# A change to a kernel

A Trainium2 kernel in raw Bass. Each change is traced through the code before it is run; then its result is given, and at the end why.

## The inputs

From the reference program:

~~~python
D_MODEL = 2048
BATCH = 1
SEQ = 256
DEPTH = 2
N_A = DEPTH // 2
N_B = DEPTH - N_A
DA_HEADS = 8
DA_HEAD_DIM = 128
DA_ROT = DA_HEAD_DIM // 4
DA_QKV = 3 * DA_HEADS * 2 * DA_HEAD_DIM
MLA_HEADS = 16
Q_LORA = 384
KV_LORA = 512
QK_NOPE = 128
QK_ROPE = 64
V_DIM = 128
D_FF = 4 * D_MODEL
ROPE_THETA = 500000.0
Q_BLOCK = 128
NORM_EPS = 1e-6
SUBLN_EPS = 1e-5
kernel_name = "yoco_diffattn_mla_hybrid"
_drawn_inputs = setup_inputs
def setup_inputs(seed: int = 0) -> dict:
    key = jax.random.key(seed)
    ks = jax.random.split(key, 24)
    f32 = jnp.float32
    def w(k, shape, fan_in):
        return jax.random.normal(k, shape, f32) * (fan_in ** -0.5)
    def gain(k, shape):
        return 1.0 + 0.02 * jax.random.normal(k, shape, f32)
    return {
        "x": jax.random.normal(ks[0], (BATCH, SEQ, D_MODEL), f32),
        "positions": jnp.broadcast_to(jnp.arange(SEQ, dtype=jnp.int32), (BATCH, SEQ)),
        "a_norm_g": gain(ks[1], (N_A, D_MODEL)),
        "a_w_qkv": w(ks[2], (N_A, D_MODEL, DA_QKV), D_MODEL),
        "a_lambda": 0.1 * jax.random.normal(ks[3], (N_A, 4, DA_HEAD_DIM), f32),
        "a_subln_g": gain(ks[4], (N_A, 2 * DA_HEAD_DIM)),
        "a_w_o": w(ks[5], (N_A, DA_HEADS * 2 * DA_HEAD_DIM, D_MODEL), DA_HEADS * 2 * DA_HEAD_DIM),
        "kv_in_norm_g": gain(ks[6], (D_MODEL,)),
        "w_dkv": w(ks[7], (D_MODEL, KV_LORA + QK_ROPE), D_MODEL),
        "kv_norm_g": gain(ks[8], (KV_LORA,)),
        "w_ukv": w(ks[9], (KV_LORA, MLA_HEADS * (QK_NOPE + V_DIM)), KV_LORA),
        "b_norm_g": gain(ks[10], (N_B, D_MODEL)),
        "b_w_dq": w(ks[11], (N_B, D_MODEL, Q_LORA), D_MODEL),
        "b_q_norm_g": gain(ks[12], (N_B, Q_LORA)),
        "b_w_uq": w(ks[13], (N_B, Q_LORA, MLA_HEADS * (QK_NOPE + QK_ROPE)), Q_LORA),
        "b_w_o": w(ks[14], (N_B, MLA_HEADS * V_DIM, D_MODEL), MLA_HEADS * V_DIM),
        "mlp_norm_g": gain(ks[15], (DEPTH, D_MODEL)),
        "w_up": w(ks[16], (DEPTH, D_MODEL, D_FF), D_MODEL),
        "w_down": w(ks[17], (DEPTH, D_FF, D_MODEL), D_FF),
        "final_norm_g": gain(ks[18], (D_MODEL,)),
    }
def setup_inputs(seed=0):
    import zlib
    import numpy as np
    out = dict(_drawn_inputs(seed))
    spreads = {}
    factors = {'a_subln_g': 4.101,
     'kv_in_norm_g': 8.0,
     'kv_norm_g': 8.0,
     'b_norm_g': 8.0,
     'b_q_norm_g': 8.0,
     'mlp_norm_g': 2.714,
     'final_norm_g': 2.868}
    for name, (base, spread) in spreads.items():
        noise = np.random.default_rng([zlib.crc32(name.encode()), seed]).standard_normal(out[name].shape)
        drawn = base * np.exp(spread * noise) if base else spread * noise
        out[name] = __import__('jax').numpy.asarray(drawn.astype(out[name].dtype))
    for name, factor in factors.items():
        out[name] = (out[name] * factor).astype(out[name].dtype)
    return out
~~~

## The kernel

This version passes the check below. Parts that the changes do not touch are left out, as marked.

~~~python
from contextlib import ExitStack
import concourse.bass as bass
import numpy as np
from concourse import mybir
F32 = mybir.dt.float32
F32R = mybir.dt.float32r
I32 = mybir.dt.int32
ALU = mybir.AluOpType
ACT = mybir.ActivationFunctionType
AX = mybir.AxisListType
P = 128
SEQ, D = 256, 2048
TT = SEQ // P
KC = D // P
NB = 512
DFF = 4 * D
DA_HEADS, DA_DIM, DA_ROT = 8, 128, 32
# ... lines 18 to 24 left out
KEYS = P + 2 * P
DA_PAIRS = DA_HEADS // 2
# ... lines 27 to 31 left out
B_QKV = 0
B_WO = B_QKV + 3 * DA_PAIRS
# ... lines 34 to 36 left out
B_MLA = B_RQ + 1
# ... lines 38 to 71 left out
def trunk(nc, x, positions, a_w_qkv, a_lambda, a_w_o, w_dkv, w_ukv, b_w_dq, b_w_uq, b_w_o, w_up, w_down,
# ... lines 73 to 81 left out
    with ExitStack() as ctx:
# ... lines 83 to 90 left out
        opB = sb("opB", [P, KC, 2, SEQ], F32R)
# ... lines 92 to 94 left out
        stage = sb("stage", [P, TT, NB])
# ... lines 96 to 98 left out
        q_first = sb("q_first", [P, 4, P])
# ... lines 100 to 105 left out
        prob = sb("prob", [P, 4, KEYS])
        attn = sb("attn", [P, 2, KEYS])
        attnT = sb("attnT", [P, 2, KEYS])
        attnT_hl = sb("attnT_hl", [P, 2, 2, KEYS], F32R)
        o_sb = sb("o_sb", [P, 2, TT, 2 * DA_DIM])
        up_sq = o_sb[:].rearrange("p a t n -> p (a t n)").rearrange("p (t n) -> p t n", t=TT)
        v_mla = o_sb[:].rearrange("p a t n -> p (a t n)").rearrange("p (t n) -> p t n", t=TT)
# ... lines 113 to 141 left out
        ors = sb("ors", [P, 4])
        q_hi, q_lo = (q_parts[:, i, :].rearrange("p (h t) -> p h t", h=4) for i in range(2))
        qr = v_hl[:, 0].rearrange("p t (h n) -> p (t h) n", h=2)
        rope_ab = [junk[:, i, :].rearrange("p (t h w) -> p t h w", t=TT, h=4) for i in range(2)]
        weightsT = [attnT, attn]
        k_hi, k_lo = k_parts[:, 0], k_parts[:, 1]
        kr_hi, kr_lo = attnT_hl[:, 0, 0, 0:SEQ], attnT_hl[:, 1, 0, 0:SEQ]
        latents = prob[:].rearrange("p m k -> p (m k)")[:, 0:TT * (ROPE + Q_LORA)].rearrange("p (t n) -> p t n", t=TT)
        g_low = stage[:].rearrange("p t n -> p (t n)")
        g_high = prob[:].rearrange("p m k -> p (m k)")[:, 0:D // 2]
# ... lines 152 to 157 stand in the diff
        trig = prob[:, 0, :].rearrange("p (s w) -> p s w", s=2)[:, :, 0:TT * 48].rearrange(
            "p s (t f) -> p s t f", t=TT)
        turns = prob[:, 1, :].rearrange("p (s w) -> p s w", s=2)[:, :, 0:TT * 48].rearrange(
            "p s (t f) -> p s t f", t=TT)
        turns_lo = prob[:, 2, :].rearrange("p (s w) -> p s w", s=2)[:, :, 0:TT * 48].rearrange(
            "p s (t f) -> p s t f", t=TT)
        turns_hi = sb("turns_hi", [P, 2, TT, 48], F32R)
        acc = [psum(f"acc{s}", [P, 2, NB]) for s in range(2)]
        sides = psum("side", [P, 4, NB])
        side = [sides[:, i, :] for i in range(4)]
# ... lines 168 to 202 left out
        roped = sem("roped")
        qkT_done = sem("qkT_done")
        qkT_ready = sem("qkT_ready")
        qkT_lo = sem("qkT_lo")
# ... lines 207 to 229 left out
        o_ready = [sem("o_ready0"), sem("o_ready1")]
        oT_done = sem("oT_done")
        opB_hi = sem("opB_hi")
        opB_lo = sem("opB_lo")
# ... lines 234 to 333 left out
        def _(pool):
# ... lines 335 to 348 left out
            def sub_norm(p):
                pool.wait_ge(oms_ready, p + 1)
                nc.gpsimd.tensor_tensor(ors[:], oms[:], neg_half[:], ALU.pow).then_inc(ors_ready, 1)
# ... lines 352 to 362 left out
        def _(pe):
            mm, tr = nc.tensor.matmul, nc.tensor.transpose
# ... lines 365 to 383 left out
            def two_halves(b, hf, s, op, first=False, last=False, uses=0):
                for t in range(TT):
                    for h in range(2):
                        pe.wait_ge(lo_ready, 8 * b + hf + h + 1)
                        for c in range(2):
                            start, end = first and h == 0 and c == 0, last and h == 1 and c == 1
# ... lines 390 to 396 left out
                            done = mm(o, a_lo, whi[:, place, :], start=False, stop=end)
                            if end and t == 0:
# ... lines 399 to 402 left out
            def block_tok(b, s, uses, buf, n=NB, ready=None, aside=None, urgent=False):
                for hf in range(8):
                    if ready:
                        ready(hf)
                    if urgent and hf in (0, 6):
                        two_halves(b, hf, s, chunks_of(buf, 2 * hf, 4), first=hf == 0, last=hf == 6, uses=uses)
                    elif not (urgent and hf in (1, 7)):
                        half_tok(b, hf, s, chunks_of(buf, 2 * hf), n, first=hf == 0, last=hf == 7, uses=uses)
                    if aside and hf in aside:
                        aside[hf]()
            def x_sum_squares():
                pe.wait_ge(x_sums, 5)
                for t in range(TT):
                    done = mm(side[3][:, t:t + 1], sum_sb[:, P * t:P * t + P], ones[:, 0:1], start=True, stop=True)
                done.then_inc(xstat, 1)
            def keep_busy(n):
                for _ in range(n):
                    mm(side[2][:, 0:P], junk[:, 0, 0:P], junk[:, 0, 0:P], start=True, stop=True)
# ... lines 421 to 444 left out
            def transpose_qk(i, b0):
                pe.wait_ge(roped, i + 1)
                for hh in range(4):
                    for t in range(TT):
                        done = tr(side[b0 + hh // 2][:, SEQ * (hh % 2) + P * t:SEQ * (hh % 2) + P * t + P],
                                  stage[:, t, P * hh:P * hh + P], ident[:])
                done.then_inc(qkT_done, 1)
# ... lines 452 to 458 stand in the diff
                    o = side[m][:, P:KEYS]
                    mm(o, q_hi[:, m, :], k_hi[:, m, :], start=True, stop=False)
                    mm(o, q_hi[:, m, :], k_lo[:, m, :], start=False, stop=False)
                    mm(o, q_lo[:, m, :], k_hi[:, m, :], start=False, stop=True).then_inc(scores_done, 1)
            def transpose_attn(heads_before, b0, masks):
                pe.wait_ge(masked, masks)
                for h in range(2):
                    pe.wait_ge(attn_ready, 2 * heads_before + 2 * h + 2)
# ... lines 467 to 476 stand in the diff
                    a_hi, a_lo = attnT_hl[:, 0, h, :], attnT_hl[:, 1, h, :]
                    for t, parts in enumerate((((0, 0),), ((P, 0), (2 * P, 1)))):
                        o = side[h][:, SEQ * t:SEQ * t + SEQ]
                        for k, (q0, kt) in enumerate(parts):
                            keys = slice(q0, q0 + P)
                            mm(o, a_hi[:, keys], v_hl[:, 0, kt, cols], start=k == 0, stop=False)
                            mm(o, a_hi[:, keys], v_hl[:, 1, kt, cols], start=False, stop=False)
                            done = mm(o, a_lo[:, keys], v_hl[:, 0, kt, cols], start=False, stop=k == len(parts) - 1)
                    done.then_inc(pv_done, 1)
            def transpose_o(p):
                for h in range(2):
# ... lines 488 to 494 stand in the diff
                return lambda hf: pe.wait_ge(xT_lo, 4 * (first + hf // 2) + 4)
            def qkv(p, first):
                b = B_QKV + 3 * p
                prev = None if first else p - 1
                if first:
                    first_chunks()
                    for hf in range(FIRST // 2, 6):
                        pe.wait_ge(xT_lo, 2 * hf + 2)
                        half_tok(b, hf, 0, chunks_of(opA, 2 * hf))
                    pe.wait_ge(xT_lo, KC)
                    two_halves(b, 6, 0, chunks_of(opA, 12, 4), last=True)
                else:
# ... lines 507 to 519 stand in the diff
                qkv(p, False)
            last = DA_PAIRS - 1
            block_tok(B_WO, 1, U_WO[1], opB, ready=lambda hf: pe.wait_ge(opB_lo, 2 * hf + 2), aside={
                2: lambda: transpose_attn(2 * last, 2, 4 * last + 4),
                3: lambda: da_values(last, 4 * last + 4),
                4: lambda: transpose_o(last)})
            def out_proj(b0, uses):
                for j in range(1, JB):
                    s = (j + 1) % 2
                    block_tok(b0 + j, s, uses[s] + j // 2, opB)
            out_proj(B_WO, U_WO)
            def last_block(b, s, uses, other_uses):
                for hf in range(4):
                    half_tok(b, hf, s, chunks_of(opB, 2 * hf), first=hf == 0, uses=uses, by_tile=hf == 0)
                def products(o, t, hf, cols, alone, end):
                    pe.wait_ge(lo_ready, 8 * b + hf + 1)
                    for c in range(2):
                        a_hi, a_lo = (opB[:, 2 * hf + c, i, P * t:P * t + P] for i in range(2))
# ... lines 538 to 540 left out
                        done = mm(o, a_lo, w_hi, start=False, stop=end and c == 1)
                    if end:
# ... lines 543 to 550 left out
            def mlp(l, v_in):
# ... lines 552 to 561 left out
                with pe.Fori(0, QUARTERS - 1) as q:
                    with pe.Fori(0, JB // 2) as i:
                        for k in range(2):
                            block_tok(B_MLP[l] + 2 * JB * q + JB + 2 * i + k, 1 - k, u[1 - k] + U_QUARTER * q + U_UP + i, opB,
# ... lines 566 to 568 left out
                for j in range(JB):
# ... lines 570 to 574 left out
                    block_tok(B_MLP[l] + 2 * JB * q + JB + j, s, u[s] + U_QUARTER * q + U_UP + j // 2, opB,
                              ready=hidden_ready(q))
            mlp(0, V_WO)
            def transpose_ckv():
                pe.wait_ge(ckv_ready, TT)
                for k in range(2):
                    for cc in range(2):
                        for t in range(TT):
                            col = P * (2 * k + cc)
                            done = tr(side[k][:, SEQ * cc + P * t:SEQ * cc + P * t + P], stage[:, t, col:col + P], ident[:])
# ... lines 585 to 587 left out
            def transpose_cq():
# ... lines 589 to 593 left out
                pe.wait_ge(roped, 2 * DA_PAIRS + 1)
# ... lines 595 to 613 left out
            def transpose_qr(g):
                pe.wait_ge(roped, 2 * DA_PAIRS + 2 + g)
# ... lines 616 to 621 left out
                done.then_inc(qkT_done, 1)
            def mla_scores(g, pr):
# ... lines 624 to 626 left out
                if g:
                    pe.wait_ge(opB_lo, 4 * DA_PAIRS + 2 * (g - 1) + pr + 1)
# ... lines 629 to 658 left out
            def mla_group(g):
                b, prev = B_MLA + g, g - 1
# ... lines 661 to 692 left out
            def heads_ready(hf):
                pe.wait_ge(opB_lo, 4 * DA_PAIRS + hf + 1)
# ... lines 695 to 707 left out
        def _(act):
# ... lines 709 to 734 left out
            def body(b, asides=None, kind=None, nxt=None, end=11):
                for hf in range(3, end):
                    if hf < 8:
                        split(b, hf, kind)
                    else:
                        split(b + 1, hf - 8, nxt)
                    if asides and hf in asides:
                        asides[hf]()
# ... lines 743 to 751 left out
            def x_hi(v, gain):
                act.wait_ge(x_turns, v - JB + 1)
                c = JB * (v % JB)
                if gain is None:
                    fn(opA[:, c:c + 4, 0, :], x_turned, ACT.Copy).then_inc(xT_hi, 4)
                    return
                for k in range(4):
                    fn(opA[:, c + k, 0, :], x_turned[:, k, :], ACT.Copy,
# ... lines 760 to 769 left out
            def x_first_chunk(c):
                fn(opA[:, c, 0, :], xT[:, c, :] if c else x0, ACT.Copy,
# ... lines 772 to 781 left out
            def first_split(c, done):
# ... lines 783 to 786 left out
                fn(whi[:, c, :], raw[:, c // 4, c % 4, :], ACT.Copy).then_inc(done, 1)
            act.dma_start(raw[:, 0, 0, :], W_QKV[:, 0, 0:NB]).then_inc(chunk_in[0], 16)
            act.wait_ge(const_ready, 1)
            fn(rope_a[:, 0, 0, 0:4], neg_half[:], ACT.Copy)
# ... lines 791 to 800 left out
            def drain_scaled(b, s, dst, scale, n=NB):
                act.wait_ge(bank0_done, b + 1)
                for t in range(TT):
                    if t:
                        used(b)
                    fn(dst(t), acc[s][:, t, 0:n], ACT.Copy, scale=scale(t)).then_inc(drained[s], 1)
            def drain_qkv(b, s, dst, i=None):
                act.wait_ge(rs_ready, 1)
                if i is not None and not (isinstance(i, int) and i == 0):
                    act.wait_ge(qkT_done, i)
                drain_scaled(b, s, lambda t: dst[:, t, :], lambda t: rs[:, 0, t:t + 1])
            def drain_v(b):
                act.wait_ge(bank0_done, b + 1)
                for t in range(TT):
                    if t:
                        used(b)
# ... lines 817 to 826 stand in the diff
                fn(k_hi, both(2), ACT.Copy).then_inc(qkT_ready, 1)
            def exps(maps_before, maps, banks, scale):
                for m in maps:
                    act.wait_ge(bias_ready, maps_before + m + 1)
                    for t, (c0, c1) in enumerate(((0, P), (P, KEYS))):
                        done = fn(prob[:, banks[m], c0:c1], prob[:, banks[m], c0:c1], ACT.Exp, scale=scale,
                                  bias=bias[:, banks[m], t:t + 1], accum_out=rowsum[:, banks[m], t:t + 1])
                    done.then_inc(exp_done, 1)
            def copy_attnT(heads_before, b0, dst):
                for h in range(2):
                    act.wait_ge(attnT_done, heads_before + h + 1)
                    fn(dst[:, h, :], side[b0 + h][:, 0:KEYS], ACT.Copy).then_inc(attnT_ready, 1)
            def o_squares(p):
                for h in range(2):
                    act.wait_ge(pv_done, 2 * p + h + 1)
                    for t in range(TT):
                        done = fn(junk[:, h, SEQ * t:SEQ * t + SEQ], side[h][:, SEQ * t:SEQ * t + SEQ], ACT.Square,
                                  accum_out=oss[:, 2 * h + t:2 * h + t + 1])
                done.then_inc(oss_ready, 1)
# ... lines 846 to 859 stand in the diff
                pv = None if first else p - 1
                def squares_after_x(c, i):
                    x_first(c)
                    x_first_squares(i)
                if first:
                    x_first(4)
# ... lines 866 to 873 left out
                    split(b + 1, 0)
                    x_first_squares(0)
                    split(b + 1, 1)
                else:
                    body(b, end=10)
                    drain_qkv(b, 0, stage, 2 * p)
# ... lines 880 to 900 stand in the diff
                drain_v(b + 2)
                split(b + 3, 2)
                exps(4 * p, (2, 3), (0, 1, 2, 3), DA_SCALE)
            qkv(0, True)
            act.wait_ge(gains_ready, 1)
            with act.Fori(1, DA_PAIRS) as p:
                qkv(p, False)
            last = DA_PAIRS - 1
# ... lines 909 to 915 stand in the diff
                    s = (j + 1) % 2
                    body(b0 + j, {6: lambda: x_hi(v0 + j - 1, gain)})
                    x_squares(v0 + j, s, uses[s] + j // 2 + 1)
            out_proj(B_WO, U_WO, V_WO, G_MLP[0])
            def mlp(l, v_in, v_out, nxt, squares_from):
                u = U_MLP[l]
                def hid_high(q, j):
                    act.wait_ge(sqT_done, JB * (QUARTERS * l + q) + j + 1)
                    fn(opB[:, 4 * j:4 * j + 4, 0, :], sqT, ACT.Copy).then_inc(hid_hi, 1)
                def drain_up(q, j):
                    used(B_MLP[l] + 2 * JB * q + j)
                    fn(up_sq, acc[(j + 1) % 2][:], ACT.Copy).then_inc(drained[(j + 1) % 2], 2)
                def up(q, first=None):
                    for j in range(JB):
                        body(B_MLP[l] + 2 * JB * q + j, {6: lambda: hid_high(q, j - 1)} if j else first)
                        drain_up(q, j)
                up(0, {6: lambda: x_hi(v_in + JB - 1, G_MLP[l])})
                with act.Fori(0, QUARTERS - 1) as q:
                    for j in range(JB):
                        body(B_MLP[l] + 2 * JB * q + JB + j, None if j else {6: lambda: hid_high(q, JB - 1)})
                    up(q + 1)
                q = QUARTERS - 1
                for j in range(JB):
                    s = (j + 1) % 2
                    asides = {} if j else {6: lambda: hid_high(q, JB - 1)}
                    if v_out is not None and j:
                        asides[6] = lambda: x_hi(v_out + j - 1, None)
# ... lines 943 to 945 left out
                    else:
                        body(B_MLP[l] + 2 * JB * q + JB + j, asides, nxt=nxt if j == JB - 1 else None)
# ... lines 948 to 959 left out
            def latent(k, b, s, dst, n, c0):
                act.wait_ge(rs_ready, 3)
                used(b)
                for t in range(TT):
                    fn(dst[:, t, 0:n], acc[s][:, t, 0:n], ACT.Copy, scale=rs[:, 2, t:t + 1]).then_inc(drained[s], 1)
# ... lines 965 to 970 left out
            def ckv_scaled():
                act.wait_ge(lat_rs, 1)
                for t in range(TT):
                    fn(stage[:, t, :], stage[:, t, :], ACT.Copy, scale=lrs[:, 0, t:t + 1]).then_inc(ckv_ready, 1)
            def latent_hi(buf, c0, n, bank, gain, done_at):
                act.wait_ge(latT_done, done_at)
                for c in range(n):
                    b, col = bank(c)
                    fn(buf[:, c0 + c, 0, :], b[:, col:col + SEQ], ACT.Copy,
# ... lines 980 to 986 left out
            fn(kr_hi, side[2][:, 0:SEQ], ACT.Copy).then_inc(krT_ready, 1)
            latent_hi(opA, 0, 3, lambda c: (side[3], SEQ * c) if c < 2 else (side[2], SEQ), G_Q, 3)
            def mla_keys(g):
# ... lines 990 to 993 left out
                fn(k_hi, keys, ACT.Copy).then_inc(k_ready, 1)
                fn(k_first[:], keys[:, :, 0:P], ACT.Copy).then_inc(k_ready, 1)
            def mla_queries(g):
                act.wait_ge(pe_halves, 8 * (B_MLA + g) + 4)
                queries = acc[0][:].rearrange("p b (h t) -> p (b h) t", h=2)
                fn(q_hi, queries[:, :, P:SEQ], ACT.Copy).then_inc(q_ready, 1)
                fn(q_first[:], queries[:, :, 0:P], ACT.Copy).then_inc(q_ready, 1)
            def mla_v(g):
                act.wait_ge(pe_halves, 8 * (B_MLA + g) + 8)
                fn(v_mla, acc[0][:], ACT.Copy).then_inc(drained[0], 2)
            def mla_qr(g):
                act.wait_ge(qkT_done, 2 * DA_PAIRS + g + 1)
                for k in range(2):
                    half = slice(ROPE * k, ROPE * k + ROPE)
                    fn(qr[half, k::2, :], side[2][half, :].rearrange("p (h t) -> p h t", h=2),
                       ACT.Copy).then_inc(qr_hi, 1)
# ... lines 1010 to 1017 left out
            def mla_weightsT(g, pr):
                for k in range(2):
                    act.wait_ge(attnT_done, DA_HEADS + 4 * g + 2 * pr + k + 1)
                    fn(weightsT[pr][:, k, :], side[2 * pr + k][:, 0:KEYS], ACT.Copy).then_inc(attnT_ready, 1)
            def mla_hi(g, pr):
                act.wait_ge(pv_done, DA_HEADS + 2 * g + pr + 1)
                c = 4 * g + 2 * pr
                fn(opB[:, c:c + 2, 0, :], side[3 * pr][:].rearrange("p (h t) -> p h t", h=2),
                   ACT.Copy).then_inc(opB_hi, 1)
            def mla_group(g, nxt):
                b, prev = B_MLA + g, g - 1
# ... lines 1029 to 1063 left out
            act.wait_ge(opB_lo, 4 * DA_PAIRS + MLA_PAIRS)
# ... lines 1065 to 1068 left out
            for t in range(TT):
# ... lines 1070 to 1072 left out
                fn(y, y, ACT.Copy, scale=rs[:, 4, t:t + 1]).then_inc(y2_ready, 1)
# ... lines 1074 to 1080 left out
        def _(dve):
            tt_, ts_, stt = nc.vector.tensor_tensor, nc.vector.tensor_scalar, nc.vector.scalar_tensor_tensor
# ... lines 1083 to 1100 left out
            def body(b, asides=None, kind=None, nxt=None, end=11):
                for hf in range(3, end):
                    if hf < 8:
                        split(b, hf, kind)
                    else:
                        split(b + 1, hf - 8, nxt)
                    if asides and hf in asides:
                        asides[hf]()
            def used(b):
                dve.wait_ge(pe_halves, 8 * b + 8)
            def turn(dest, src, tokens):
                for a in tokens:
                    for c in range(4):
                        rows, cols = (slice(32 * k, 32 * k + 32) for k in (a, c))
                        done = nc.vector.transpose(
                            dest[cols].rearrange("p f (t n) -> p f t n", t=TT)[:, :, :, rows],
                            src[rows].rearrange("p t (f n) -> p f t n", f=4)[:, :, :, cols])
                return done
# ... lines 1119 to 1124 left out
            def x_lo(v, gain):
                dve.wait_ge(x_turns, v - JB + 1)
                c = JB * (v % JB)
                if gain is None:
                    dve.wait_ge(xT_hi, 4 * v + 4)
                    tt_(opA[:, c:c + 4, 1, :], x_turned, opA[:, c:c + 4, 0, :].bitcast(F32),
                        ALU.subtract).then_inc(xT_lo, 4)
                    return
                for k in range(4):
                    dve.wait_ge(xT_hi, 4 * v + k + 1)
                    stt(out=opA[:, c + k, 1, :], in0=x_turned[:, k, :], scalar=gains[:, gain + c + k:gain + c + k + 1],
                        in1=opA[:, c + k, 0, :].bitcast(F32), op0=ALU.mult, op1=ALU.subtract).then_inc(xT_lo, 1)
# ... lines 1137 to 1139 left out
            def stream_stats(t, squared):
# ... lines 1141 to 1143 left out
                ts_(xms2[:, t, :], xms[:, t, :], 1.0 / D, EPS, ALU.mult, ALU.add).then_inc(xstat, 1)
# ... lines 1145 to 1152 left out
            def angles():
                dve.wait_ge(small_in, 48)
                tt_(lam_rows[:, 0:4:2, :], lam_rows[:, 0:4:2, :], lam_rows[:, 1:4:2, :], ALU.mult).then_inc(lam_step, 1)
# ... lines 1156 to 1180 left out
            def start_lambda():
                dve.wait_ge(lam_step, 3)
                tt_(lam_s[:, 4:5], lam_s[:, 3:4], lam_s[:, 2:3], ALU.subtract).then_inc(lam_step, 1)
                dve.wait_ge(lam_step, 4)
                ts_(lam_s[:, 5:6], lam_s[:, 4:5], LAM_INIT, None, ALU.subtract).then_inc(lam_step, 1)
                dve.wait_ge(tables_ready, 4)
            neg_lam = lam_s[:, 5:6]
            def other_gains():
                ts_(gains[:, G_SUB:G_END], gains[:, G_SUB:G_END], 1.0 - LAM_INIT, None, ALU.mult).then_inc(gains_ready, 1)
            def x_first_chunk(c):
                dve.wait_ge(xT_hi, c + 1)
                stt(out=opA[:, c, 1, :], in0=xT[:, c, :] if c else x0, scalar=gains[:, G_A + c:G_A + c + 1],
                    in1=opA[:, c, 0, :].bitcast(F32), op0=ALU.mult, op1=ALU.subtract).then_inc(xT_lo, 1)
# ... lines 1194 to 1196 left out
            def x_first_sum(i):
                quads = [xT[:, 4 * c:4 * c + 4, :].rearrange("p c t -> p (c t)") for c in (1, 2, 3, 0)]
                dve.wait_ge(xsq, 2 * i + 2)
                if i == 1:
                    tt_(sum_sb[:], quads[0], quads[1], ALU.add).then_inc(x_sums, 1)
                else:
                    dve.wait_ge(x_sums, i - 1)
                    tt_(sum_sb[:], sum_sb[:], quads[i], ALU.add).then_inc(x_sums, 1)
            def x_fold_sums():
                for k, n in enumerate((2 * SEQ, SEQ)):
                    dve.wait_ge(x_sums, 3 + k)
                    tt_(sum_sb[:, 0:n], sum_sb[:, 0:n], sum_sb[:, n:2 * n], ALU.add).then_inc(x_sums, 1)
            def first_stats():
                dve.wait_ge(xstat, 1)
                ts_(xms2[:, 0, :], side[3][:, 0:TT], 1.0 / D, EPS, ALU.mult, ALU.add).then_inc(xstat, 1)
            def first_split(c, ready, done):
                dve.wait_ge(ready, c // 2 + 1)
                tt_(wlo[:, c, :], raw[:, c // 4, c % 4, :], whi[:, c, :].bitcast(F32), ALU.subtract).then_inc(done, 1)
# ... lines 1215 to 1221 left out
            def rotate(view, cos, sin, heads, width, i, dest=None):
                h = width // 2
                def b(tab, c0, c1):
                    return tab[:, :, c0:c1].unsqueeze(2).to_broadcast([P, TT, heads, c1 - c0])
# ... lines 1226 to 1229 left out
                tt_(a, view, b(cos, 0, width), ALU.mult).then_inc(rope_parts, 1)
                tt_(c[:, :, :, 0:h], view[:, :, :, h:width], b(sin, 0, h), ALU.mult).then_inc(rope_parts, 1)
                tt_(c[:, :, :, h:width], view[:, :, :, 0:h], b(sin, h, width), ALU.mult).then_inc(rope_parts, 1)
                dve.wait_ge(rope_parts, 3 * i + 3)
                if dest is None:
                    tt_(view, a, c, ALU.add).then_inc(roped, 1)
                else:
                    shape = [P, TT, 2, width]
                    tt_(dest.rearrange("p t (h w) -> p t h w", h=2), a.to_broadcast(shape), c.to_broadcast(shape),
                        ALU.add).then_inc(roped, 1)
            def rope_qk(p, k):
                dve.wait_ge(drained[k], (4 if k == 0 else 2) * p + 2)
                if not (isinstance(p, int) and p == 0 and k == 0):
                    dve.wait_ge(roped, 2 * p + k)
                rotate(stage[:].rearrange("p t (h w) -> p t h w", w=DA_DIM)[:, :, :, 0:DA_ROT], cosA, sinA, 4,
                       DA_ROT, 2 * p + k)
            def softmax_bias(maps_before, m, bank, scale):
                dve.wait_ge(scores_done, maps_before + m + 1)
                tt_(prob[:, m, :], bank[:, 0:KEYS], mask[:], ALU.add).then_inc(masked, 1)
                dve.wait_ge(masked, maps_before + m + 1)
                nc.vector.tensor_reduce(nmax[:, m, 0:1], prob[:, m, 0:P], AX.X, ALU.max)
                nc.vector.tensor_reduce(nmax[:, m, 1:2], prob[:, m, P:KEYS], AX.X, ALU.max).then_inc(maxed, 1)
                dve.wait_ge(maxed, maps_before + m + 1)
# ... lines 1253 to 1261 stand in the diff
            def da_attnT_lo(p):
                for h in range(2):
                    dve.wait_ge(attnT_ready, 2 * p + h + 1)
                    tt_(attnT_hl[:, 1, h, :], side[2 + h][:, 0:KEYS], attnT_hl[:, 0, h, :].bitcast(F32),
                        ALU.subtract).then_inc(attnT_lo, 1)
            def v_lo(p, t):
                dve.wait_ge(v_hi, TT * p + t + 1)
                stt(out=v_hl[:, 1, t, :], in0=acc[0][:, t, :], scalar=rs[:, 0, t:t + 1],
                    in1=v_hl[:, 0, t, :].bitcast(F32), op0=ALU.mult, op1=ALU.subtract).then_inc(drained[0], 1)
            def da_softmax(p, maps):
                for m in maps:
                    softmax_bias(4 * p, m, side[m], DA_SCALE)
            def da_weights(p):
# ... lines 1275 to 1277 left out
                ts_(rneg[:], rinv[:], neg_lam, None, ALU.mult).then_inc(rneg_ready, 1)
                tiles = [(h, t, c0, c1) for h in range(2) for t, (c0, c1) in enumerate(((0, P), (P, KEYS)))]
                for h, t, c0, c1 in tiles:
                    ts_(prob[:, 2 * h, c0:c1], prob[:, 2 * h, c0:c1], rinv[:, 2 * h, t:t + 1], None,
                        ALU.mult).then_inc(half_attn, 1)
                dve.wait_ge(rneg_ready, p + 1)
                for k, (h, t, c0, c1) in enumerate(tiles):
                    dve.wait_ge(half_attn, 4 * p + k + 1)
                    stt(out=attn[:, h, c0:c1], in0=prob[:, 2 * h + 1, c0:c1], scalar=rneg[:, 2 * h + 1, t:t + 1],
                        in1=prob[:, 2 * h, c0:c1], op0=ALU.mult, op1=ALU.add).then_inc(attn_ready, 1)
            def o_means(p):
                dve.wait_ge(oss_ready, p + 1)
                ts_(oms[:], oss[:], 1.0 / (2 * DA_DIM), SUB_EPS, ALU.mult, ALU.add).then_inc(oms_ready, 1)
# ... lines 1291 to 1304 stand in the diff
            def qkv(p, first):
                b = B_QKV + 3 * p
                pv = None if first else p - 1
                def last_sum():
                    x_first_sum(3)
                    x_fold_sums()
# ... lines 1311 to 1319 left out
                    last_sum()
                else:
                    body(b, {4: lambda: da_weights(pv)}, end=10)
                    rope_qk(p, 0)
                    split(b + 1, 2)
                def lambda_and_rope():
# ... lines 1326 to 1344 stand in the diff
                    da_softmax(p, (3,))
                asides.update({6: lambda: k_low(p), 8: lambda: da_softmax(p, (0, 1)), 9: softmax_and_values})
                body(b + 2, asides, end=10)
                v_lo(p, 1)
                split(b + 3, 2)
            qkv(0, True)
            with dve.Fori(1, DA_PAIRS) as p:
                qkv(p, False)
            last = DA_PAIRS - 1
            def mean_and_scale():
# ... lines 1355 to 1361 stand in the diff
                for t in range(TT):
                    tt_(xs[:, t, cols], acc[s][:, t, :], xs[:, t, cols], ALU.add).then_inc(drained[s], 1)
            def out_proj(b0, uses, v0, gain):
                add_product(b0, 1, uses[1], slice(0, NB))
                x_turn(v0, (0,), 1, 2 * (uses[1] + 1))
                for j in range(1, JB):
                    s = (j + 1) % 2
                    body(b0 + j, x_turned_over(v0 + j - 1, gain, 1 - s, 2 * (uses[1 - s] + (j - 1) // 2 + 1)))
                    add_product(b0 + j, s, uses[s] + j // 2, slice(NB * j, NB * j + NB))
                    x_turn(v0 + j, (0,), s, 2 * (uses[s] + j // 2 + 1))
            out_proj(B_WO, U_WO, V_WO, G_MLP[0])
            def g_columns(j):
                return (g_low if j < 2 else g_high)[:, NB * (j % 2):NB * (j % 2) + NB]
            def mlp(l, v_in, v_out, nxt):
                u = U_MLP[l]
                def square_up(q, j):
                    s = (j + 1) % 2
                    dve.wait_ge(drained[s], 2 * (u[s] + U_QUARTER * q + j // 2 + 1))
                    stt(out=up_sq, in0=up_sq, scalar=0.0, in1=up_sq, op0=ALU.max, op1=ALU.mult).then_inc(sq_done, 1)
                def up_turn(q, j, tokens):
                    dve.wait_ge(sq_done, JB * (QUARTERS * l + q) + j + 1)
                    done = turn(sqT, up_sq, tokens)
                    if 3 in tokens:
                        done.then_inc(sqT_done, 1)
                def hid_low(q, j):
# ... lines 1387 to 1389 left out
                    tt_(opB[:, 4 * j:4 * j + 4, 1, :], sqT, opB[:, 4 * j:4 * j + 4, 0, :].bitcast(F32),
                        ALU.subtract).then_inc(hid_lo, 2)
                def turned(q, j):
                    return {3: lambda: up_turn(q, j, (0, 1)), 4: lambda: up_turn(q, j, (2, 3)), 5: lambda: hid_low(q, j)}
                def up(q, first=None):
                    for j in range(JB):
                        body(B_MLP[l] + 2 * JB * q + j, turned(q, j - 1) if j else first)
                        square_up(q, j)
                def with_norm_weight(j):
                    dve.wait_ge(g_out_in, 32)
                    for t in range(TT):
                        dve.wait_ge(xsq, 2 * (V_MLP1 + j) + t + 1)
                        y = xs[:, t, NB * j:NB * j + NB]
                        tt_(y, y, g_columns(j), ALU.mult).then_inc(xg_ready, 1)
                def add_scaled(b, s, prior, cols):
# ... lines 1405 to 1407 left out
                    for t in range(TT):
                        stt(out=xs[:, t, cols], in0=acc[s][:, t, :], scalar=rs[:, 2 * l + 1, t:t + 1],
                            in1=xs[:, t, cols], op0=ALU.mult, op1=ALU.add).then_inc(drained[s], 1)
                up(0, {**x_turned_over(v_in + JB - 1, G_MLP[l], 0, 2 * u[0]), 7: lambda: stream_stats(2 * l + 1, True)})
                with dve.Fori(0, QUARTERS - 1) as q:
                    for j in range(JB):
                        b, s = B_MLP[l] + 2 * JB * q + JB + j, (j + 1) % 2
                        body(b, None if j else turned(q, JB - 1))
# ... lines 1416 to 1418 left out
                for j in range(JB):
                    b, s = B_MLP[l] + 2 * JB * q + JB + j, (j + 1) % 2
                    asides = {} if j else turned(q, JB - 1)
                    if v_out is not None and j:
                        asides = x_turned_over(v_out + j - 1, None, 1 - s,
# ... lines 1424 to 1437 left out
            def latent_stats(k, width):
                dve.wait_ge(lat_ss, 2 * k + 2)
                ts_(lms[:, k, :], lss[:, k, :], 1.0 / width, EPS, ALU.mult, ALU.add).then_inc(lat_ms, 1)
            def latent_lo(buf, c0, n, bank, before, gain):
                for c in range(n):
                    dve.wait_ge(latT_hi, before + min(n, 2 * (c // 2) + 2))
                    b, col = bank(c)
                    stt(out=buf[:, c0 + c, 1, :], in0=b[:, col:col + SEQ], scalar=gains[:, gain + c:gain + c + 1],
                        in1=buf[:, c0 + c, 0, :].bitcast(F32), op0=ALU.mult, op1=ALU.subtract).then_inc(latT_lo, 1)
# ... lines 1447 to 1452 left out
            dve.wait_ge(roped, 2 * DA_PAIRS)
# ... lines 1454 to 1457 left out
            tt_(kr_lo, side[2][:, 0:SEQ], kr_hi.bitcast(F32), ALU.subtract).then_inc(krT_ready, 1)
            def score_scales():
                dve.wait_ge(lat_rs, 2)
                for k, scale in enumerate((MLA_SCALE, -MLA_SCALE)):
                    ts_(q_scale[:, k, :], lrs[:, 1, :], scale, None, ALU.mult).then_inc(q_scaled, 1)
                dve.wait_ge(q_scaled, 2)
            def mla_rope(g):
                dve.wait_ge(pe_halves, 8 * (B_MLA + g) + 6)
                dve.wait_ge(roped, 2 * DA_PAIRS + 1 + g)
# ... lines 1467 to 1471 left out
                tt_(a, view, b(cosB, 0, ROPE), ALU.mult).then_inc(rope_sums, 1)
                tt_(c[:, :, :, 0:h], view[:, :, :, h:ROPE], b(sinB, 0, h), ALU.mult).then_inc(rope_sums, 1)
                tt_(c[:, :, :, h:ROPE], view[:, :, :, 0:h], b(sinB, h, ROPE), ALU.mult).then_inc(drained[1], 2)
                dve.wait_ge(rope_sums, 2 * g + 2)
                dve.wait_ge(drained[1], 2 * (U_MLA[1] + 2 * g + 1) + 2)
                tt_(stage[:, :, 0:4 * ROPE].rearrange("p t (h w) -> p t h w", h=4), a, c, ALU.add).then_inc(roped, 1)
            def mla_softmax(g, pr):
                maps = 4 * DA_PAIRS + 4 * g
                for m in (2 * pr, 2 * pr + 1):
                    dve.wait_ge(scores_done, maps + m + 1)
                    tt_(prob[:, m, :], side[m][:, 0:KEYS], mask[:], ALU.add).then_inc(masked, 1)
                    dve.wait_ge(masked, maps + m + 1)
                    nc.vector.tensor_reduce(nmax[:, m, 0:1], prob[:, m, 0:P], AX.X, ALU.max)
                    nc.vector.tensor_reduce(nmax[:, m, 1:2], prob[:, m, P:KEYS], AX.X, ALU.max).then_inc(maxed, 1)
                    dve.wait_ge(maxed, maps + m + 1)
                    tt_(bias[:, m, :], nmax[:, m, :], q_scale[:, 1, :], ALU.mult).then_inc(bias_ready, 1)
            def mla_weights(g, pr):
                for m in (2 * pr, 2 * pr + 1):
# ... lines 1490 to 1492 left out
                    for t, (c0, c1) in enumerate(((0, P), (P, KEYS))):
                        ts_(prob[:, m, c0:c1], prob[:, m, c0:c1], rinv[:, m, t:t + 1], None,
                            ALU.mult).then_inc(attn_ready, 1)
            def mla_k_lo(g):
                dve.wait_ge(k_ready, 2 * g + 2)
                tt_(k_lo, acc[1][:].rearrange("p b (h t) -> p (b h) t", h=2), k_hi.bitcast(F32),
                    ALU.subtract).then_inc(drained[1], 2)
            def mla_q_lo(g):
                dve.wait_ge(q_ready, 2 * g + 2)
                tt_(q_lo, acc[0][:].rearrange("p b (h t) -> p (b h) t", h=2)[:, :, P:SEQ], q_hi.bitcast(F32),
                    ALU.subtract).then_inc(drained[0], 2)
# ... lines 1504 to 1510 left out
            def mla_lo(g, pr):
                dve.wait_ge(opB_hi, 4 * DA_PAIRS + 2 * g + pr + 1)
                c = 4 * g + 2 * pr
                tt_(opB[:, c:c + 2, 1, :], side[3 * pr][:].rearrange("p (h t) -> p h t", h=2),
                    opB[:, c:c + 2, 0, :].bitcast(F32), ALU.subtract).then_inc(opB_lo, 1)
            def mla_group(g, nxt):
                b, prev = B_MLA + g, g - 1
# ... lines 1518 to 1556 left out
            ts_(xms_most[:], xms[:, 4, :], 1.0 / D, EPS, ALU.mult, ALU.add).then_inc(xstat, 1)
# ... lines 1558 to 1562 left out
            def with_gain(t, part, k):
                columns = slice(D - NB + part.start, D - NB + part.stop)
                dve.wait_ge(x_last, k)
                tt_(y_last[:, t, part], xs[:, t, columns], g_columns(JB - 1)[:, part], ALU.mult).then_inc(xg_ready, 1)
            def scaled(t, squares, most, k):
                dve.wait_ge(xsq, 2 * (V_MLP1 + JB - 1) + k)
                dve.wait_ge(xstat, 9 + k)
                ts_(xms2[:, 4, t:t + 1], squares, 1.0 / D, most, ALU.mult, ALU.add).then_inc(xstat, 1)
                dve.wait_ge(rs_ready, 5 + t)
                dve.wait_ge(xg_ready, 2 * (JB - 1) + k)
                for y in (xs[:, t, 0:NB], xs[:, t, NB:2 * NB], y_last[:, t, :]):
                    ts_(y, y, rs[:, 4, t:t + 1], None, ALU.mult).then_inc(out_ready[t], 1)
# ... lines 1575 to 1584 left out
            ts_(xms_part[:], xss_part[:, 0:1], 1.0 / D, xms_most[:, 1:2], ALU.mult, ALU.add).then_inc(xstat, 1)
# ... lines 1586 to 1605 left out
~~~

## The check

Each version is built for the chip and then run in the instruction-level simulator with its race detector on. The run must end, and the outputs must be finite and agree with the reference within bounds. A version can fail by a data race, a semaphore race, a deadlock, NaN or inf, wrong values, a read of memory that it has not written, or a refusal by the build. The simulator fills memory that was never written with NaN and refuses most reads of bytes that still belong to an earlier tile. The race detector takes semaphore waits and drains, with what follows from them, as order. Queue order serves between TensorE's matmuls and transposes, except in the row-tile case below; on another engine it does not order a compute instruction's write after an earlier compute instruction's read, whatever the distance. It also counts as data races, when nothing orders them, two engines on one PSUM bank and 32-partition quadrant, reads included; two matmuls from different row tiles of one tiling mode into one bank and quadrant; and two Pool instructions in which different Q7 cores both read or both write the same 16 partitions, the cores being counted from each operand's start partition. A wait on an engine's compute instruction covers its earlier compute instructions. Most reads of SBUF or PSUM bytes last written under another tensor's name are refused, padding included.

## Change 1, to the kernel above

~~~diff
--- before.py
+++ after.py
@@ -152,6 +152,8 @@
         y_last = o_sb[:].rearrange("p h t (a n) -> p (h t a) n", a=1).rearrange("p (t k) n -> p t (k n)", t=TT)
         last_cols = (slice(0, SEQ), slice(SEQ, NB))
         sum_sb = junk[:].rearrange("p a n -> p (a n)")
+        o_da = o_sb[:].rearrange("p a t n -> p (a t n)").rearrange("p (t h n) -> p t h n", t=TT, h=2)
+        da_turned = prob[:].rearrange("p m k -> p (m k)")[:, 0:4 * SEQ].rearrange("p (f t) -> p f t", f=4)
         x_turned = o_sb[:].rearrange("p a t n -> p (a t) n")
         sqT = junk[:].rearrange("p h (f t) -> p (h f) t", f=2)
         lam_rows = o_sb[:, 0].rearrange("p t (a n) -> p (t a) n", a=2)
@@ -452,7 +454,8 @@
             def da_scores(p, first=False):
                 pe.wait_ge(qkT_lo, 2 * p + 2)
                 if not first:
-                    pe.wait_ge(opB_lo, 4 * p)
+                    for h in range(2):
+                        pe.wait_ge(o_ready[h], p)
                 for m in range(4):
                     mm(side[m][:, 0:P], q_first[:, m, :], k_first[:, m, :], start=True, stop=True)
                 for m in range(4):
@@ -467,10 +470,8 @@
                     for k in range(3):
                         done = tr(side[b0 + h][:, P * k:P * k + P], attn[:, h, P * k:P * k + P], ident[:])
                     done.then_inc(attnT_done, 1)
-            def da_values(p, v_drained, lows=None):
+            def da_values(p, v_drained):
                 pe.wait_ge(drained[0], v_drained)
-                if lows is not None:
-                    pe.wait_ge(qkT_lo, lows)
                 for h in range(2):
                     pe.wait_ge(attnT_lo, 2 * p + h + 1)
                     cols = slice(2 * DA_DIM * h, 2 * DA_DIM * (h + 1))
@@ -488,7 +489,7 @@
                     pe.wait_ge(o_ready[h], p + 1)
                     for e in range(2):
                         for t in range(TT):
-                            done = tr(side[h][:, SEQ * e + P * t:SEQ * e + P * t + P], o_sb[:, h, t, P * e:P * e + P],
+                            done = tr(side[h][:, SEQ * e + P * t:SEQ * e + P * t + P], o_da[:, t, h, P * e:P * e + P],
                                       ident[:])
                     done.then_inc(oT_done, 1)
             def opA_ready(first):
@@ -507,13 +508,10 @@
                     block_tok(b, 0, 2 * p, opA, urgent=True)
                 block_tok(b + 1, 1, p, opA, urgent=True, aside={2: x_sum_squares} if first else {
                     1: lambda: transpose_attn(2 * prev, 2, 4 * prev + 4),
-                    2: lambda: transpose_qk(2 * p, 0),
-                    4: lambda: da_values(prev, 4 * prev + 4, 2 * prev + 3)})
+                    4: lambda: da_values(prev, 4 * prev + 4)})
                 aside = {3: lambda: transpose_qk(2 * p + 1, 2), 5: lambda: da_scores(p, first)}
                 if first:
                     aside[1] = lambda: transpose_qk(2 * p, 0)
-                else:
-                    aside[1] = lambda: transpose_o(prev)
                 block_tok(b + 2, 0, 2 * p + 1, opA, urgent=True, aside=aside)
             qkv(0, True)
             with pe.Fori(1, DA_PAIRS) as p:
@@ -817,10 +815,10 @@
                     fn(v_hl[:, 0, t, :], acc[0][:, t, :], ACT.Copy, scale=rs[:, 0, t:t + 1]).then_inc(v_hi, 1)
             def both(b0, n=2):
                 return sides[:, b0:b0 + n, :].rearrange("p b (h t) -> p (b h) t", h=2)
-            def copy_q(p):
+            def copy_q(p, turned):
                 act.wait_ge(qkT_done, 2 * p + 1)
-                fn(q_first[:], both(0)[:, :, 0:P], ACT.Copy)
-                fn(q_hi, both(0)[:, :, P:SEQ], ACT.Copy).then_inc(qkT_ready, 1)
+                fn(q_first[:], turned[:, :, 0:P], ACT.Copy)
+                fn(q_hi, turned[:, :, P:SEQ], ACT.Copy).then_inc(qkT_ready, 1)
             def copy_k(p):
                 act.wait_ge(qkT_done, 2 * p + 2)
                 fn(k_first[:], both(2)[:, :, 0:P], ACT.Copy)
@@ -846,14 +844,14 @@
             def o_scale(p):
                 act.wait_ge(ors_ready, p + 1)
                 for t in range(TT):
-                    done = fn(o_sb[:, 1, t, :], side[1][:, SEQ * t:SEQ * t + SEQ], ACT.Copy,
+                    done = fn(o_da[:, t, 1, :], side[1][:, SEQ * t:SEQ * t + SEQ], ACT.Copy,
                               scale=ors[:, 2 + t:3 + t])
                 done.then_inc(o_ready[1], 1)
-            def o_hi(p):
+            def o_hi(p, turned):
                 for h in range(2):
                     act.wait_ge(oT_done, 2 * p + h + 1)
                     for e in range(2):
-                        fn(opB[:, bass.ds(4 * p + 2 * h + e, 1), 0, :], side[h][:, SEQ * e:SEQ * e + SEQ].unsqueeze(1),
+                        fn(opB[:, bass.ds(4 * p + 2 * h + e, 1), 0, :], turned[:, 2 * h + e:2 * h + e + 1, :],
                            ACT.Copy, scale=gains[:, G_SUB + e:G_SUB + e + 1]).then_inc(opB_hi, 1)
             def qkv(p, first):
                 b = B_QKV + 3 * p
@@ -880,21 +878,23 @@
                 split(b + 1, 2)
                 def first_drain():
                     drain_qkv(b, 0, stage, 2 * p)
+                def o_scale_copy_q():
+                    o_scale(pv)
+                    copy_q(p, da_turned)
                 def copy_q_drain_k():
-                    copy_q(p)
+                    copy_q(p, both(0))
                     drain_qkv(b + 1, 1, stage, 2 * p + 1)
                 body(b + 1, {5: first_drain, 8: start_tables} if first else {
                     4: lambda: copy_attnT(2 * pv, 2, attnT_hl[:, 0]),
-                    5: lambda: copy_q(p),
                     7: lambda: o_squares(pv),
-                    8: lambda: o_scale(pv)}, end=10)
+                    8: o_scale_copy_q}, end=10)
                 if first:
                     split(b + 2, 2)
                     asides = {3: copy_q_drain_k}
                 else:
                     drain_qkv(b + 1, 1, stage, 2 * p + 1)
                     split(b + 2, 2)
-                    asides = {4: lambda: o_hi(pv)}
+                    asides = {5: lambda: o_hi(pv, da_turned)}
                 asides.update({6: lambda: copy_k(p),
                                9: lambda: exps(4 * p, (0, 1), (0, 1, 2, 3), DA_SCALE)})
                 body(b + 2, asides, end=10)
@@ -909,7 +909,7 @@
             def squares_and_scale():
                 o_squares(last)
                 o_scale(last)
-            body(B_WO, {4: lambda: copy_attnT(2 * last, 2, attnT_hl[:, 0]), 6: squares_and_scale, 7: lambda: o_hi(last)})
+            body(B_WO, {4: lambda: copy_attnT(2 * last, 2, attnT_hl[:, 0]), 6: squares_and_scale, 7: lambda: o_hi(last, both(0))})
             def out_proj(b0, uses, v0, gain):
                 x_squares(v0, 1, uses[1] + 1)
                 for j in range(1, JB):
@@ -1253,9 +1253,20 @@
                 ts_(bias[:, m, :], nmax[:, m, :], -scale, None, ALU.mult).then_inc(bias_ready, 1)
             def both(b0, n=2):
                 return sides[:, b0:b0 + n, :].rearrange("p b (h t) -> p (b h) t", h=2)
-            def q_low(p):
+            def q_turn(p, tokens):
+                dve.wait_ge(roped, 2 * p + 1)
+                done = turn(da_turned, stage, tokens)
+                if 3 in tokens:
+                    done.then_inc(qkT_done, 1)
+            def o_turn(p, tokens):
+                for h in range(2):
+                    dve.wait_ge(o_ready[h], p + 1)
+                done = turn(da_turned, o_da.rearrange("p t h n -> p t (h n)"), tokens)
+                if 3 in tokens:
+                    done.then_inc(oT_done, 2)
+            def q_low(p, turned):
                 dve.wait_ge(qkT_ready, 2 * p + 1)
-                tt_(q_lo, both(0)[:, :, P:SEQ], q_hi.bitcast(F32), ALU.subtract).then_inc(qkT_lo, 1)
+                tt_(q_lo, turned[:, :, P:SEQ], q_hi.bitcast(F32), ALU.subtract).then_inc(qkT_lo, 1)
             def k_low(p):
                 dve.wait_ge(qkT_ready, 2 * p + 2)
                 tt_(k_lo, both(2), k_hi.bitcast(F32), ALU.subtract).then_inc(qkT_lo, 1)
@@ -1291,14 +1302,14 @@
             def o_scale(p):
                 dve.wait_ge(ors_ready, p + 1)
                 for t in range(TT):
-                    done = ts_(o_sb[:, 0, t, :], side[0][:, SEQ * t:SEQ * t + SEQ], ors[:, t:t + 1], None, ALU.mult)
+                    done = ts_(o_da[:, t, 0, :], side[0][:, SEQ * t:SEQ * t + SEQ], ors[:, t:t + 1], None, ALU.mult)
                 done.then_inc(o_ready[0], 1)
-            def o_lo(p):
+            def o_lo(p, turned):
                 for h in range(2):
                     dve.wait_ge(opB_hi, 4 * p + 2 * h + 2)
                     for e in range(2):
                         stt(out=opB[:, bass.ds(4 * p + 2 * h + e, 1), 1, :],
-                            in0=side[h][:, SEQ * e:SEQ * e + SEQ].unsqueeze(1),
+                            in0=turned[:, 2 * h + e:2 * h + e + 1, :],
                             scalar=gains[:, G_SUB + e:G_SUB + e + 1],
                             in1=opB[:, bass.ds(4 * p + 2 * h + e, 1), 0, :].bitcast(F32), op0=ALU.mult,
                             op1=ALU.subtract).then_inc(opB_lo, 1)
@@ -1326,19 +1337,27 @@
                     start_lambda()
                     rope_qk(p, 0)
                 def q_low_rope_k():
-                    q_low(p)
+                    q_low(p, both(0))
                     rope_qk(p, 1)
+                def weights_lo_and_turn():
+                    da_attnT_lo(pv)
+                    q_turn(p, (1,))
+                def q_low_and_turn_o():
+                    q_low(p, da_turned)
+                    o_turn(pv, (0, 1))
                 body(b + 1, {3: angles, 4: first_stats, 5: whole_turns, 7: last_angles, 8: other_gains,
                              9: lambda_and_rope} if first else {
-                    4: lambda: da_attnT_lo(pv), 5: lambda: q_low(p),
-                    7: lambda: o_means(pv), 8: lambda: o_scale(pv)}, end=10)
+                    3: lambda: q_turn(p, (0,)), 4: weights_lo_and_turn, 5: lambda: q_turn(p, (2,)),
+                    6: lambda: q_turn(p, (3,)), 7: lambda: o_means(pv), 8: lambda: o_scale(pv),
+                    9: q_low_and_turn_o}, end=10)
                 if first:
                     split(b + 2, 2)
                     asides = {3: q_low_rope_k}
                 else:
                     rope_qk(p, 1)
                     split(b + 2, 2)
-                    asides = {4: lambda: o_lo(pv)}
+                    asides = {3: lambda: o_turn(pv, (2,)), 4: lambda: o_turn(pv, (3,)),
+                              7: lambda: o_lo(pv, da_turned)}
                 def softmax_and_values():
                     da_softmax(p, (2,))
                     v_lo(p, 0)
@@ -1355,7 +1374,7 @@
                 o_means(last)
                 o_scale(last)
             body(B_WO, {3: lambda: da_weights(last), 4: lambda: da_attnT_lo(last), 6: mean_and_scale,
-                        7: lambda: o_lo(last)})
+                        7: lambda: o_lo(last, both(0))})
             dve.wait_ge(x_in, 16 * JB)
             def add_product(b, s, uses, cols):
                 used(b)
~~~

### Trace

1. Hunks in order.
- Views: `o_da` is `o_sb` as [P, t, h, 256]. `da_turned` is the first 1024 floats per partition of `prob` as [P, 4, 256], so maps 0 and 1 (384 each) and 256 floats of map 2.
- PE `da_scores`: the `opB_lo` wait becomes two `o_ready[h]` waits.
- PE `da_values`: `lows` and its `qkT_lo` wait go.
- PE `transpose_o`: reads `o_da`.
- PE `qkv`: later pairs lose `transpose_qk(2 * p, 0)` and `transpose_o(prev)`.
- ACT: `copy_q` and `o_hi` take a source view; `o_scale` writes `o_da`; `copy_q` moves to aside 8, `o_hi` to aside 5; the last `o_hi` uses `both(0)`.
- DVE: new `q_turn` (+1 `qkT_done`) and `o_turn` (+2 `oT_done`); `q_low` and `o_lo` take a view; `o_scale` writes `o_da`; the asides are rescheduled, and the last `o_lo` uses `both(0)`.

2. Shapes. `prob` has 4 * 384 = 1536 floats, and 1024 fit. `turn` rearranges its destination as "p f (t n)" with t=2, n=128, and its source as "p t (f n)" with f=4. `stage` is [P, 2, 512] and `o_da.rearrange("p t h n -> p t (h n)")` is [P, 2, 512], so both split into f=4, n=128. Blocks are 32x32 fp32, SBUF to SBUF, the form that the VectorE page allows. In `o_hi`, `turned[:, 2 * h + e:2 * h + e + 1, :]` is [P, 1, 256] against `opB[:, ds, 0, :]`, which is [P, 1, 256]. Feature chunk 2h+e at (t, token) lands at column 128t+token, matching what the PE transposes gave. The operands raise no build objection.

3. Does `q_turn(p, (0,))` overwrite `prob` while `da_weights(pv)` still reads it? Trip p=1: in body b DVE runs `da_weights(0)` at aside 4, whose last `stt` reads maps 0 to 3. Then comes `rope_qk(1, 0)`, whose final `tt_` raises `roped` to 3. `q_turn` opens with `dve.wait_ge(roped, 2 * p + 1)`, which is 3. That add is a later DVE instruction, and a wait on it covers the earlier reads. Trip p=3 waits for 7 likewise. The start of the turn is ordered.

4. Counts of `qkT_done`. Pair 0: PE adds 1 and 2. Pair 1: `q_turn` with token 3 adds the third, and PE `transpose_qk(3, 2)` waits for `roped` 4, which DVE raises after that turn. `drain_qkv(b + 1, 1, stage, 2 * p + 1)` waits for 3 before overwriting `stage`, so the turn's reads are done. Through p=3 the values are 7 and 8. The two incrementing engines are ordered by the rope.

5. Counts of `oT_done`. `o_turn(0)` gives 2, `o_turn(1)` 4, `o_turn(2)` 6; PE `transpose_o(3)` adds 7 and 8. `o_hi(3)` waits for 7, then 8. For pair 0 the waits are 1 and 2, both met by the +2. The PE increments come after `o_ready` 4, later in the chain.

6. PSUM in `da_scores`. It writes sides 0 to 3. For p=1 it waits for `o_ready[0]` and `o_ready[1]` at 1. The DVE `o_scale` reads side 0, and the ACT `o_scale` reads side 1 after `o_squares` has read both, so those waits cover the readers of sides 0 and 1. Sides 2 and 3 hold turned K, and `k_low` raises `qkT_lo` to 4, which `pe.wait_ge(qkT_lo, 2 * p + 2)` covers. The bank hand-over holds.

7. Does `copy_q(p, da_turned)` finish before `o_turn(pv)` overwrites the view? On ACT, `o_scale(pv)` comes before `copy_q`, so `o_ready[1]` alone does not cover it. `q_low` first waits for `qkT_ready` 2p+1, incremented by the second copy of `copy_q`, and that covers both ACT reads.

8. Does DVE's own `q_low` finish reading before `o_turn` writes? The aside at 9 is `q_low(p, da_turned)` followed at once by `o_turn(pv, (0, 1))`. `q_low` issues `tt_(q_lo, turned[:, :, P:SEQ], q_hi..., ALU.subtract).then_inc(qkT_lo, 1)`, which reads columns 128 to 255 of all four chunks. `o_turn` waits only on `o_ready[h]` at p, which is 1 on the first trip. `o_ready[0]` is raised by DVE's `o_scale` at aside 8, before `q_low`; `o_ready[1]` by ACT's `o_scale`, before even `copy_q`. Neither increment follows `q_low`.

The first transposes, a=0, write rows 0 to 31 of both t halves, so columns 0 to 31 and 128 to 159. The t=1 part lies inside the range `q_low` reads, as do columns 160 to 191 for a=1. The completion increment `qkT_lo` 2p+1 is awaited by nothing on DVE between the two. Under the stated check, DVE queue order does not order a write after an earlier read. This is an unordered pair on trips p=1, 2 and 3, whatever the timing.

9. Is the other end of the view guarded? At aside 7 of body b+2, `o_lo(pv, da_turned)` reads all of `da_turned`. At aside 8, `da_softmax(p, (0, 1))` writes `prob[:, 0, :]` after `dve.wait_ge(scores_done, ...)`. The PE scores wait for `qkT_lo` 2p+2, raised by `k_low` at aside 6, before `o_lo`, and for `o_ready`, older still. The former `pe.wait_ge(opB_lo, 4 * p)`, which would have followed `o_lo`, is gone. The waits inside `split` are left out and might order this pair, so this second write after read is only likely. No `split` stands between the pair in step 8.

10. Would `o_turn` tokens 2 and 3 or `o_hi` fail sooner? `o_turn(pv, (2,))` at aside 3 of b+2 follows `rope_qk(p, 1)`, whose internal `rope_parts` wait is on DVE instructions after `q_low`, so that later turn is ordered. `o_hi` waits for `oT_done`, which the token-3 turn raises after all the others. These do not precede the finding.

11. Weighing. The shapes, counts and PSUM hand-overs hold, and no cycle of waits appears in the printed lines. The pair in step 8 is certain on every schedule and met first, on trip p=1; the pair in step 9 comes later and depends partly on unseen waits. Values would probably come out right, since the engine runs in order, but the race detector should report DVE's transposes into `prob` against the read by `q_low`. The forecast is a data race.

Verdict before the run: it fails with a data race (chance of passing: 6 in 100).

### Result

The version failed with a data race.

~~~text
RaceCondition: Single-core race (core 0)
WRITE(prob) without proper synchronization with prior op READ(prob) which is DVE instruction #157, but this WRITE is only synchronized with DVE instructions through #155.
Prior Instruction I-9433 : DVE TensorTensor wait:S[qkT_ready]>=R[DVE_tmp_9367] out=[dt.float32r@q_parts_set+512:[[1024, 128], [1, 512]]] in=[dt.float32@prob_set+128:[[1536, 128], [256, 4], [1, 128]], dt.float32@q_parts_set:[[1024, 128], [1, 512]]] op=AluOpType.subtract  update:S[qkT_lo]++1
Current Instruction I-9436 : DVE StreamTranspose wait:S[o_ready1]>=R[DVE_DVE___fori_9272_i_snap_9275] out=[dt.float32@prob_set:[[1536, 32], [128, 8], [1, 32]]] in=[dt.float32@o_sb_set:[[1024, 32], [128, 4], [512, 2], [1, 32]]] 
~~~

## Trying a fix

Step 8 found it: I-9433, DVE #157, is q_low's read of prob columns 128 to 255; I-9436 is the first transpose of o_turn, covered only through #155. A qkT_lo wait is needed between them; the same slip in step 9 gets an opB_lo wait.

~~~diff
--- before.py
+++ after.py
@@ -1314,4 +1314,5 @@
                             in1=opB[:, bass.ds(4 * p + 2 * h + e, 1), 0, :].bitcast(F32), op0=ALU.mult,
                             op1=ALU.subtract).then_inc(opB_lo, 1)
+                dve.wait_ge(opB_lo, 4 * p + 4)
             def qkv(p, first):
                 b = B_QKV + 3 * p
@@ -1345,4 +1346,5 @@
                 def q_low_and_turn_o():
                     q_low(p, da_turned)
+                    dve.wait_ge(qkT_lo, 2 * p + 1)
                     o_turn(pv, (0, 1))
                 body(b + 1, {3: angles, 4: first_stats, 5: whole_turns, 7: last_angles, 8: other_gains,
~~~

Before q_low of pair p, qkT_lo stands at 2p, so its own increment meets 2p+1 and covers the read before o_turn writes. Each o_lo adds four to opB_lo, so 4p+4 is met by DVE instructions already issued and covers the reads before da_softmax writes prob. Neither wait can close a cycle. The remaining risk is a hidden pair involving prob or o_sb in left-out lines; the printed hand-overs appear ordered. Chance of passing: 86 in 100.

The patched version passed the check.

The run confirms that the two waits together pass the check; the patched version was not run on a chip. The `qkT_lo` wait cures the reported race. The `opB_lo` wait was not tested alone, and left-out `split` waits may already order its pair. Inside `o_lo` it also runs for the last pair, which reads `both(0)`. The change otherwise stays whole.

## Why change 1 failed

The deciding rule is the check's: on DVE, queue order does not order a write after an earlier read. Before the change, later pairs turned q and o on PE into PSUM sides 0 and 1. PE waited for `qkT_lo` in `da_values` before overwriting q, and for `opB_lo` in `da_scores` before overwriting o.

Chip harm is open (not run). The Trainium skill's VectorE page measures stale reads after writes and says that an instruction that is not held starts earlier, which does not settle a write after a read.

The trace in hindsight. One clause is false: step 3 says that the last `stt` of `da_weights` reads maps 0 to 3. That `stt` reads only maps 2 and 3, and the four together read maps 0 to 3; the ordering concluded there still holds. Step 8 decided it, and the result confirms its reading of queue order on DVE.

Step 9 rested on left-out `split` waits and called its pair only likely. The message does not name that pair. The patched version orders it with `dve.wait_ge(opB_lo, 4 * p + 4)` at the end of `o_lo`; whether the failing version needed that wait is not run.

To carry over. When a change lets an engine other than TensorE overwrite bytes that the same engine read earlier, look, between the read and the overwrite, for an explicit drain of that engine or for a wait on the last reader's increment or on anything ordered after that read, such as the increment of a later compute instruction of that engine. A wait on an older producer, such as `o_ready` here, does not cover that reader.
